# A change to a kernel

A Trainium2 kernel in Tile. Each change is traced through the code before it is run; then its result is given, and at the end why.

## The inputs

From the reference program:

~~~python
D_MODEL = 1024
BATCH = 1
SEQ = 256
DEPTH = 1
N_MIXERS = 4
NORM_EPS = 1e-6
NEG_INF = -1e30
F32 = jnp.float32
MOBA_HEADS = 16
MOBA_HEAD_DIM = D_MODEL // MOBA_HEADS
MOBA_BLOCK = 256
MOBA_TOPK = 3
MOBA_Q_CHUNK = 16
RWKV_HEAD_DIM = 64
RWKV_HEADS = D_MODEL // RWKV_HEAD_DIM
RWKV_DECAY_LORA = 64
RWKV_AAA_LORA = 64
RWKV_GATE_LORA = 160
RWKV_GN_EPS = 64e-5
RWKV_N_MIX = 6
SSD_D_INNER = 2 * D_MODEL
SSD_HEAD_DIM = 64
SSD_HEADS = SSD_D_INNER // SSD_HEAD_DIM
SSD_GROUPS = 4
SSD_STATE = 128
SSD_CONV = 4
SSD_CHUNK = 128
SSD_CONV_DIM = SSD_D_INNER + 2 * SSD_GROUPS * SSD_STATE
SSD_IN_DIM = SSD_D_INNER + SSD_CONV_DIM + SSD_HEADS
SSD_NORM_EPS = 1e-5
CONF_KERNEL = 31
CONF_LN_EPS = 1e-5
D_FF = 2816
FFN_CONV = 3
HEAD_DIM = 64
N_SB_HEADS = 8
N_FOX_HEADS = 8
SB_WIDTH = N_SB_HEADS * HEAD_DIM
FOX_WIDTH = N_FOX_HEADS * HEAD_DIM
MIX_WIDTH = SB_WIDTH + FOX_WIDTH
IN_WIDTH = 3 * SB_WIDTH + 3 * FOX_WIDTH + N_FOX_HEADS
BLOCK_Q = 128
N_MOD = 9
EPS = 1e-6
def setup_inputs(seed=0):
    out = dict(first_inputs(seed))
    for name, value in second_inputs(seed + 1).items():
        if name != "x":
            out[name + "_2"] = value
    return out
def setup_inputs(seed=0):
    import zlib
    import numpy as np
    out = dict(_drawn_inputs(seed))
    spreads = {}
    factors = {'norm_mix': 6.647,
     'norm_ffn': 3.605,
     'ffn_conv_b': 6.878,
     'b_mod_2': 3.667,
     'g_ffn1_2': 6.365,
     'g_mix_2': 4.587,
     'g_q_2': 8.0,
     'g_k_2': 8.0,
     'g_ffn2_2': 7.975}
    for name, (base, spread) in spreads.items():
        noise = np.random.default_rng([zlib.crc32(name.encode()), seed]).standard_normal(out[name].shape)
        drawn = base * np.exp(spread * noise) if base else spread * noise
        out[name] = jnp.asarray(drawn.astype(out[name].dtype))
    for name, factor in factors.items():
        out[name] = (out[name] * factor).astype(out[name].dtype)
    return out
~~~

## The kernel

This version passes the check below.

~~~python
from contextlib import ExitStack
import numpy as np
import concourse.bass as bass
import concourse.tile as tile
from concourse import mybir
from concourse.masks import make_identity
from concourse._compat import with_exitstack
F32 = mybir.dt.float32
F32R = mybir.dt.float32r
AF = mybir.ActivationFunctionType
ALU = mybir.AluOpType
AX = mybir.AxisListType
P = 128
T = 256
D = 1024
KT = D // P
NJ = 2816 // P
NPAIR = 8
PC = 1024
EPS = 1e-6
BIG = float(2.0**100)
def _stream():
    s = []
    for w in ("a", "b"):
        qk = [[(w, "q", p), (w, "k", p)] for p in range(NPAIR)]
        s += qk[0] + qk[1] + [(w, "v", i) for i in range(4)]
        for p in range(2, NPAIR):
            s += qk[p]
            if p == V1_AT[w] + 2:
                s += [(w, "v", i) for i in range(4, 8)]
        s += [(w, "o", p) for p in range(NPAIR)]
        for f in ("0", "1") if w == "a" else ("2",):
            s += [(f, "g", 0), (f, "u", 0)]
            for j in range(1, NJ):
                s += [(f, "g", j), (f, "u", j), (f, "d", j - 1)]
            s.append((f, "d", NJ - 1))
    return s
V1_AT = {"a": 2, "b": 0}
PIECES = _stream()
NPIECES = len(PIECES)
PER_LOAD = 2
SB_FOX = [0, 4, 1, 5, 2, 6, 3, 7]
VEC = {}
_off = 0
for _n, _w in (("nm", 8), ("nf", 8), ("nfin", 8), ("g1", 8), ("gm", 8), ("g2", 8), ("bmod", 72),
               ("gq", 4), ("gk", 4), ("cw0", 44), ("cw1", 44), ("cw2", 44), ("cb", 44), ("bf", 1)):
    VEC[_n] = (_off, _w)
    _off += _w
NVEC = _off
@with_exitstack
def block_kernel(ctx: ExitStack, tc: tile.TileContext, xT, vec, crep, wstream, wf, wmod, out):
    nc = tc.nc
    act, dve, pool, pe = nc.scalar, nc.vector, nc.gpsimd, nc.tensor
    const = ctx.enter_context(tc.tile_pool(name="const", bufs=1))
    work = ctx.enter_context(tc.tile_pool(name="work", bufs=2))
    wpool = ctx.enter_context(tc.tile_pool(name="wpool", bufs=3))
    psum = ctx.enter_context(tc.tile_pool(name="psum", bufs=4, space=bass.MemoryType.PSUM))
    uid = [0]
    def nm(s):
        uid[0] += 1
        return f"{s}_{uid[0]}"
    def bank():
        return psum.tile([P, 512], F32, tag="rot", name=nm("rot"), bufs=4)
    def acc_bank(i):
        return psum.tile([P, 512], F32, tag=f"acc{i}", name=nm("acc"), bufs=1)
    def accs():
        return [acc_bank(i) for i in range(4)]
    def wt(n=512):
        return work.tile([P, 512], F32, tag="w", name=nm("w"), bufs=8)[:, 0:n]
    def rt(n=384):
        return work.tile([P, 384], F32R, tag="r", name=nm("r"), bufs=12)[:, 0:n]
    def f32(ap):
        return ap.bitcast(F32)
    def mm(o, lhsT, rhs, start=False, stop=False):
        pe.matmul(o, lhsT, rhs, start=start, stop=stop, skip_group_check=True)
    def mm3(o, sh, sl, mh, ml, start=False, stop=False):
        mm(o, sh, mh, start=start)
        mm(o, sh, ml)
        mm(o, sl, mh, stop=stop)
    x = const.tile([P, KT, T], F32, tag="x", name="x")
    for i in range(4):
        act.dma_start(x[:, 2 * i : 2 * i + 2], xT[:, 2 * i : 2 * i + 2])
    vecs = const.tile([P, NVEC], F32, tag="vecs", name="vecs")
    act.dma_start(vecs, vec)
    def vcol(name, i=0, n=1):
        o = VEC[name][0] + i
        return vecs[:, o : o + n]
    index_of = {pc: i for i, pc in enumerate(PIECES)}
    raw, hi, lo = {}, {}, {}
    LOAD_AHEAD, SPLIT_AHEAD = 6, 4
    state = {"loaded": 0, "split": 0}
    def load_to(i):
        while state["loaded"] <= min(i, NPIECES - 1):
            n = state["loaded"]
            k = min(PER_LOAD, NPIECES - n)
            t = wpool.tile([P, PER_LOAD * PC], F32, tag="w32", name=nm("w32"), bufs=4)
            nc.sync.dma_start(t[:, : k * PC], wstream[:, n * PC : (n + k) * PC])
            for i_ in range(k):
                raw[PIECES[n + i_]] = t[:, i_ * PC : (i_ + 1) * PC]
            state["loaded"] += k
    def split_to(i):
        while state["split"] <= min(i, NPIECES - 1):
            pc = PIECES[state["split"]]
            load_to(state["split"])
            h = wpool.tile([P, PC], F32R, tag="wh", name=nm("wh"), bufs=6)
            l = wpool.tile([P, PC], F32R, tag="wl", name=nm("wl"), bufs=6)
            act.copy(h, raw[pc])
            dve.tensor_tensor(out=l, in0=raw[pc], in1=f32(h), op=ALU.subtract)
            hi[pc], lo[pc] = h, l
            state["split"] += 1
    def weights(pc):
        i = index_of[pc]
        load_to(i + LOAD_AHEAD)
        split_to(i + SPLIT_AHEAD)
        return hi[pc], lo[pc]
    load_to(3)
    wfs = const.tile([P, KT, 8], F32, tag="wfs", name="wfs")
    act.dma_start(wfs, wf)
    def big(tag, dt):
        return const.tile([P, 1536], dt, tag=tag, name=nm(tag), bufs=1)
    vh, vl = [None, None], [None, None]
    def v_alloc():
        for i in range(2):
            for lst, tag in ((vh, "va" if i == 0 else "vb"), (vl, "vc" if i == 0 else "vd")):
                lst[i] = big(tag, F32R).rearrange("p (t a f) -> p t a f", t=2, a=4)
                pool.memset(f32(lst[i][:, :, :, 64:128]), 0.0)
    ident = const.tile([P, P], F32, tag="ident", name="ident")
    make_identity(nc, ident)
    identr = const.tile([P, P], F32R, tag="identr", name="identr")
    dve.tensor_copy(identr, ident)
    ones = const.tile([P, P], F32, tag="ones", name="ones")
    pool.memset(ones, 1.0)
    mhalf = const.tile([P, 8], F32, tag="mhalf", name="mhalf")
    pool.memset(mhalf, -0.5)
    cmask = const.tile([P, 384], F32, tag="cmask", name="cmask")
    pool.memset(cmask, 0.0)
    for o in (0, 256):
        pool.affine_select(out=cmask[:, o : o + P], in_=cmask[:, o : o + P], compare_op=ALU.is_ge,
                           fill=BIG, base=0, pattern=[[-1, P]], channel_multiplier=1)
    tmp = wt(384)
    pool.memset(tmp, 0.0)
    for o in (0, 256):
        pool.affine_select(out=tmp[:, o : o + P], in_=tmp[:, o : o + P], compare_op=ALU.is_gt,
                           fill=-BIG, base=0, pattern=[[1, P]], channel_multiplier=-1)
    smask = const.tile([P, 384], F32R, tag="smask", name="smask")
    dve.tensor_copy(smask, tmp)
    tmp2 = wt(256)
    pool.memset(tmp2, -1.0)
    pool.affine_select(out=tmp2[:, 0:P], in_=tmp2[:, 0:P], compare_op=ALU.is_ge,
                       fill=0.0, base=0, pattern=[[-1, P]], channel_multiplier=1)
    ntri = const.tile([P, 256], F32R, tag="ntri", name="ntri")
    dve.tensor_copy(ntri, tmp2)
    ctri = const.tile([P, 256], F32, tag="ctri", name="ctri")
    pool.memset(ctri, 1.0)
    pool.affine_select(out=ctri[:, 0:P], in_=ctri[:, 0:P], compare_op=ALU.is_ge,
                       fill=0.0, base=0, pattern=[[1, P]], channel_multiplier=-1)
    hsel = const.tile([P, 2], F32, tag="hsel", name="hsel")
    pool.memset(hsel, 1.0)
    pool.affine_select(out=hsel[:, 0:1], in_=hsel[:, 0:1], compare_op=ALU.is_ge,
                       fill=0.0, base=63, pattern=[[0, 1]], channel_multiplier=-1)
    pool.affine_select(out=hsel[:, 1:2], in_=hsel[:, 1:2], compare_op=ALU.is_ge,
                       fill=0.0, base=-64, pattern=[[0, 1]], channel_multiplier=1)
    fsel = const.tile([P, 8], F32R, tag="fsel", name="fsel")
    tmp3 = wt(8)
    pool.memset(tmp3, 0.0)
    for b in (0, -32):
        pool.affine_select(out=tmp3, in_=tmp3, compare_op=ALU.not_equal, fill=1.0, base=b,
                           pattern=[[-1, 8]], channel_multiplier=1)
    dve.tensor_copy(fsel, tmp3)
    ftr = const.tile([P, T], F32R, tag="ftr", name="ftr")
    pool.memset(f32(ftr), 0.0)
    lf40 = const.tile([P, 2, 40], F32, tag="lf40", name="lf40")
    pool.memset(lf40, 0.0)
    hh = const.tile([P, KT, T], F32R, tag="hh", name="hh")
    hl = const.tile([P, KT, T], F32R, tag="hl", name="hl")
    osto = const.tile([P, 2, NPAIR, T], F32R, tag="osto", name="osto")
    modacc = const.tile([P, 72], F32, tag="modacc", name="modacc")
    mod = const.tile([P, 72], F32, tag="mod", name="mod")
    cst = {}
    mstate = {"loaded": 0, "done": 0}
    def mod_start(limit):
        mstate["limit"] = limit
        cst["c"] = big("vd", F32)[:, 0:D]
        act.dma_start(cst["c"], crep)
        act.activation(cst["c"], cst["c"], AF.Silu)
    def mod_load(to):
        while mstate["loaded"] < min(to, mstate["limit"]):
            i = mstate["loaded"]
            raw[("m", i)] = big(("va", "vb", "vc")[i % 3], F32)[:, 0:D]
            nc.sync.dma_start(raw[("m", i)], wmod[:, i])
            mstate["loaded"] += 1
    def mod_steps(k):
        for _ in range(k):
            i = mstate["done"]
            if i >= 72:
                return
            mod_load(i + 3)
            tc.keep_in_program_order(
                dve.scalar_tensor_tensor(out=raw[("m", i)], in0=raw[("m", i)], scalar=1.0, in1=cst["c"],
                                         op0=ALU.mult, op1=ALU.mult, accum_out=modacc[:, i : i + 1]))
            mstate["done"] += 1
    gm = {}
    def mod_vectors(s, gname):
        o = 24 * s
        dve.tensor_tensor(out=mod[:, o : o + 16], in0=modacc[:, o : o + 16],
                          in1=vcol("bmod", o, 16), op=ALU.add)
        a = const.tile([P, 8], F32, tag=f"ga{s}", name=f"ga{s}")
        dve.scalar_tensor_tensor(out=a, in0=mod[:, o + 8 : o + 16], scalar=1.0, in1=vcol(gname, 0, 8),
                                 op0=ALU.add, op1=ALU.mult)
        gm[s] = (a, mod[:, o : o + 8])
    def mod_gate(s, f):
        o = 24 * s + 16
        dve.tensor_tensor(out=mod[:, o : o + 8], in0=modacc[:, o : o + 8],
                          in1=vcol("bmod", o, 8), op=ALU.add)
        g = const.tile([P, 8], F32, tag=f"gate{s}", name=f"gate{s}")
        dve.tensor_scalar(g, mod[:, o : o + 8], 1.0, f, op0=ALU.add, op1=ALU.mult)
        return g
    def sumsq(b, col, k, scale=1.0):
        sq = wt(T)
        act.activation(sq, x[:, k], AF.Square, scale=scale)
        for i in range(2):
            mm(b[:, col + i : col + i + 1], sq[:, i * P : (i + 1) * P], ones[:, 0:1],
               start=(k == 0 and i == 0 and col == 0), stop=(k == KT - 1))
    def spread(rs):
        dg = wt(T).rearrange("p (i q) -> p i q", i=2)
        r = bank()
        for i in range(2):
            dve.tensor_scalar(dg[:, i], ones, rs[:, i : i + 1], None, op0=ALU.mult)
            pe.transpose(r[:, i * P : (i + 1) * P], dg[:, i], ident)
        row = work.tile([P, T], F32, tag="row", name=nm("row"))
        act.copy(row, r[:, 0:T])
        return row
    def rstd(s):
        u = work.tile([P, 2], F32, tag="nu", name=nm("nu"))
        dve.tensor_scalar(u, s, 1.0 / D, EPS, op0=ALU.mult, op1=ALU.add)
        r = work.tile([P, 2], F32, tag="nr", name=nm("nr"))
        pool.tensor_tensor(out=r, in0=u, in1=mhalf[:, 0:2], op=ALU.pow)
        return r
    def raw_tiles(g):
        for k in range(KT):
            raw_tile(k, g)
    def raw_tile(k, g):
        act.activation(hh[:, k], x[:, k], AF.Copy, scale=g[:, k : k + 1])
        dve.scalar_tensor_tensor(out=hl[:, k], in0=x[:, k], scalar=g[:, k : k + 1], in1=f32(hh[:, k]),
                                 op0=ALU.mult, op1=ALU.subtract)
    def apply_norm(row, g, shift):
        for k in range(KT):
            t = wt(T)
            dve.scalar_tensor_tensor(out=t, in0=x[:, k], scalar=g[:, k : k + 1], in1=row,
                                     op0=ALU.mult, op1=ALU.mult)
            if shift is None:
                act.copy(hh[:, k], t)
                dve.tensor_tensor(out=hl[:, k], in0=t, in1=f32(hh[:, k]), op=ALU.subtract)
            else:
                act.activation(hh[:, k], t, AF.Identity, bias=shift[:, k : k + 1])
                dve.scalar_tensor_tensor(out=hl[:, k], in0=t, scalar=shift[:, k : k + 1],
                                         in1=f32(hh[:, k]), op0=ALU.add, op1=ALU.subtract)
    def shift_pair(shift):
        if shift is None:
            return None
        sp = const.tile([P, KT, 2], F32R, tag="shp", name=nm("shp"))
        act.copy(sp[:, :, 0], shift)
        dve.tensor_tensor(out=sp[:, :, 1], in0=shift, in1=f32(sp[:, :, 0]), op=ALU.subtract)
        return sp
    def shift_product(sp, pa, pb):
        if sp is None:
            return None
        b = bank()
        for s, pc in enumerate((pa, pb)):
            wh, wl = weights(pc)
            o = b[:, 2 * s : 2 * s + 2]
            for k in range(KT):
                c = slice(k * P, (k + 1) * P)
                mm(o, wh[:, c], sp[:, k], start=(s == 0 and k == 0))
                mm(o, wl[:, c], sp[:, k], stop=(k == KT - 1))
        cs = work.tile([P, 2], F32, tag="cs", name=nm("cs"))
        dve.tensor_reduce(cs, b[:, 0:4].rearrange("p (s c) -> p s c", s=2), axis=AX.X, op=ALU.add)
        return cs
    def late_norm(b, row, cs):
        u = wt()
        for s in range(2):
            dve.tensor_tensor(out=u[:, s * T : (s + 1) * T], in0=b[:, s * T : (s + 1) * T], in1=row, op=ALU.mult)
        if cs is not None:
            for s in range(2):
                dve.tensor_scalar(u[:, s * T : (s + 1) * T], u[:, s * T : (s + 1) * T], cs[:, s : s + 1], None,
                                  op0=ALU.add)
        return u
    def begin(g, shift, units, row_fn=None):
        sp = shift_pair(shift)
        cs = [shift_product(sp, *u) for u in units]
        if row_fn is None:
            b = bank()
            for k in range(KT):
                sumsq(b, 0, k)
            row_fn = lambda: spread(rstd(b[:, 0:2]))
        bs = [bank(), bank()]
        two_tiles(bs[0], *units[0])
        row = row_fn()
        two_tiles(bs[1], *units[1])
        apply_norm(row, g, shift)
        return [late_norm(b, row, c) for b, c in zip(bs, cs)]
    def add_to_x(acc, gate, then=None):
        for m in range(KT):
            a = acc[m // 2][:, (m % 2) * T : (m % 2) * T + T]
            if gate is None:
                dve.tensor_tensor(out=x[:, m], in0=a, in1=x[:, m], op=ALU.add)
            else:
                dve.scalar_tensor_tensor(out=x[:, m], in0=a, scalar=gate[:, m : m + 1], in1=x[:, m],
                                         op0=ALU.mult, op1=ALU.add)
            if m % 2 and then is not None:
                then(m - 1)
                then(m)
    def proj_back(acc, pc, ah, al, first, last):
        wh, wl = weights(pc)
        for m in range(KT):
            o = acc[m // 2][:, (m % 2) * T : (m % 2) * T + T]
            c = slice(m * P, (m + 1) * P)
            mm3(o, wh[:, c], wl[:, c], ah, al, start=(first and m % 2 == 0), stop=last)
    def two_tiles(b, pa, pb):
        ws = (weights(pa), weights(pb))
        for k in range(KT):
            c = slice(k * P, (k + 1) * P)
            for s in range(2):
                mm3(b[:, s * T : (s + 1) * T], ws[s][0][:, c], ws[s][1][:, c], hh[:, k], hl[:, k],
                    start=(k == 0 and s == 0), stop=(k == KT - 1))
    def ffn(f, g, shift, per_unit, row_fn=None):
        us = begin(g, shift, [((f, "g", j), (f, "u", j)) for j in range(2)], row_fn)
        acc = accs()
        pend = None
        for j in range(NJ):
            if j < 2:
                b = us[j]
            else:
                b = bank()
                two_tiles(b, (f, "g", j), (f, "u", j))
            a, sg, ah, al = wt(T), wt(T), rt(T), rt(T)
            if f == "0":
                cc = wt().rearrange("p (s t) -> p s t", s=2)
                for s in range(2):
                    act.activation(cc[:, s], b[:, s * T : (s + 1) * T], AF.Identity,
                                   bias=vcol("cb", s * NJ + j), scale=vcol("cw2", s * NJ + j))
                for s in range(2):
                    for tap in (1, 2):
                        dve.scalar_tensor_tensor(
                            out=cc[:, s, tap:], in0=b[:, s * T : (s + 1) * T - tap],
                            scalar=vcol(f"cw{2 - tap}", s * NJ + j), in1=cc[:, s, tap:],
                            op0=ALU.mult, op1=ALU.add)
                act.activation(sg, cc[:, 0], AF.Silu)
                dve.tensor_tensor(out=a, in0=sg, in1=cc[:, 1], op=ALU.mult)
            else:
                act.activation(sg, b[:, 0:T], AF.Silu)
                dve.tensor_tensor(out=a, in0=b[:, T : 2 * T], in1=sg, op=ALU.mult)
            act.copy(ah, a)
            dve.tensor_tensor(out=al, in0=a, in1=f32(ah), op=ALU.subtract)
            per_unit(j)
            if pend is not None:
                proj_back(acc, (f, "d", j - 1), *pend, first=(j == 1), last=False)
            pend = (ah, al)
        proj_back(acc, (f, "d", NJ - 1), *pend, first=False, last=True)
        return acc
    def v_chunk(w, c):
        bs = [bank(), bank()]
        for i in range(4):
            wh, wl = weights((w, "v", 4 * c + i))
            for kk in range(2):
                k = 2 * i + kk
                r = slice(kk * 512, (kk + 1) * 512)
                for t in range(2):
                    o = bs[t]
                    tk = slice(t * P, (t + 1) * P)
                    mm(o, hh[:, k, tk], wh[:, r], start=(k == 0))
                    mm(o, hh[:, k, tk], wl[:, r])
                    mm(o, hl[:, k, tk], wh[:, r], stop=(k == KT - 1))
        for t in range(2):
            src = bs[t].rearrange("p (a s f) -> p a s f", a=4, s=2)
            for s in range(2):
                oh = vh[c][:, t, :, s * 128 : s * 128 + 64]
                ol = vl[c][:, t, :, s * 128 : s * 128 + 64]
                act.copy(oh, src[:, :, s])
                dve.tensor_tensor(out=ol, in0=src[:, :, s], in1=f32(oh), op=ALU.subtract)
    def qk_tiles(w, p):
        b = bank()
        two_tiles(b, (w, "q", p), (w, "k", p))
        return b
    def qk_tile_pair():
        return (work.tile([P, 2, T], F32R, tag="qkh", name=nm("qkh"), bufs=3),
                work.tile([P, 2, T], F32R, tag="qkl", name=nm("qkl"), bufs=3))
    def qk_plain(b, scale):
        qh, ql = qk_tile_pair()
        act.activation(qh[:, 0], b[:, 0:T], AF.Copy, scale=scale)
        act.copy(qh[:, 1], b[:, T : 2 * T])
        dve.scalar_tensor_tensor(out=ql[:, 0], in0=b[:, 0:T], scalar=scale, in1=f32(qh[:, 0]),
                                 op0=ALU.mult, op1=ALU.subtract)
        dve.tensor_tensor(out=ql[:, 1], in0=b[:, T : 2 * T], in1=f32(qh[:, 1]), op=ALU.subtract)
        return qh, ql
    def qk_normed(b, fp, gq, gk):
        sq, qk = wt(), wt()
        act.activation(sq, b, AF.Square)
        act.copy(qk, b)
        s = bank()
        for c in range(4):
            mm(s[:, 2 * c : 2 * c + 2], sq[:, c * P : (c + 1) * P], hsel, start=(c == 0), stop=True)
        u = work.tile([P, 8], F32, tag="hu", name=nm("hu"))
        dve.tensor_scalar(u, s[:, 0:8], 1.0 / 64, EPS, op0=ALU.mult, op1=ALU.add)
        r = work.tile([P, 8], F32, tag="hr", name=nm("hr"))
        pool.tensor_tensor(out=r, in0=u, in1=mhalf, op=ALU.pow)
        re = wt().rearrange("p (c f) -> p c f", c=8)
        dve.tensor_copy(re, r.unsqueeze(2).to_broadcast([P, 8, 64]))
        rb = bank()
        for c in range(4):
            pe.transpose(rb[:, c * P : (c + 1) * P], re[:, 2 * c : 2 * c + 2].rearrange("p a b -> p (a b)"), ident)
        for i, g in ((0, gq), (1, gk)):
            dve.scalar_tensor_tensor(out=qk[:, i * T : (i + 1) * T], in0=qk[:, i * T : (i + 1) * T],
                                     scalar=g[:, fp : fp + 1], in1=rb[:, i * T : (i + 1) * T],
                                     op0=ALU.mult, op1=ALU.mult)
        qh, ql = qk_tile_pair()
        act.copy(qh.rearrange("p a b -> p (a b)"), qk)
        dve.tensor_tensor(out=ql.rearrange("p a b -> p (a b)"), in0=qk,
                          in1=f32(qh.rearrange("p a b -> p (a b)")), op=ALU.subtract)
        return qh, ql
    def rows(s):
        return slice(64 * s, 64 * s + 64)
    att = {"n": 0, "late": False}
    def att_bank():
        if att["late"]:
            return bank()
        att["n"] += 1
        return acc_bank(att["n"] % 4)
    def softmax_scores(qk):
        qh, ql = qk
        bs = [att_bank(), att_bank()]
        for t, (o, n) in enumerate(((0, P), (P, T))):
            tk = slice(t * P, (t + 1) * P)
            for i, (sq, sk) in enumerate(((qh, qh), (qh, ql), (ql, qh))):
                for s in range(2):
                    r = rows(s)
                    mm(bs[s][:, o : o + n], sq[r, 0, tk], sk[r, 1, 0:n], start=(t == 0 and i == 0), stop=(i == 2))
        return bs
    def softmax_probs(b, fq=None, fk=None):
        if fk is not None:
            mm(b[:, 0:P], fk, ftr[:, 0:P])
            mm(b[:, P:384], fk, ftr[:, 0:T], stop=True)
        sm = wt(384)
        mn = work.tile([P, 2], F32, tag="mn", name=nm("mn"), bufs=4)
        for t, (o, n) in enumerate(((0, P), (P, T))):
            dve.tensor_tensor_reduce(sm[:, o : o + n], b[:, o : o + n], cmask[:, o : o + n], 1.0, 3.0e38,
                                     ALU.add, ALU.min, mn[:, t : t + 1])
        if fq is not None:
            mz = work.tile([P, 2], F32, tag="mz", name=nm("mz"), bufs=4)
            pool.tensor_tensor(out=mz, in0=mn, in1=fq, op=ALU.subtract)
            mn = work.tile([P, 2], F32, tag="mn2", name=nm("mn2"), bufs=4)
            pool.tensor_tensor(out=mn, in0=mz, in1=fq, op=ALU.add)
        pr = wt(384)
        sums = work.tile([P, 2], F32, tag="sums", name=nm("sums"), bufs=4)
        for t, (o, n) in enumerate(((0, P), (P, T))):
            act.activation(pr[:, o : o + n], sm[:, o : o + n], AF.Exp, bias=mn[:, t : t + 1], scale=-1.0,
                           accum_out=sums[:, t : t + 1])
        rs = work.tile([P, 2], F32, tag="rs", name=nm("rs"), bufs=4)
        dve.reciprocal(rs, sums)
        for t, (o, n) in enumerate(((0, P), (P, T))):
            dve.tensor_scalar(pr[:, o : o + n], pr[:, o : o + n], rs[:, t : t + 1], None, op0=ALU.mult)
        return pr
    def probs_transposed(pr):
        b = att_bank()
        pe.transpose(b[:, 0:P], pr[:, 0:P], ident)
        pe.transpose(b[:, P : 2 * P], pr[:, P : 2 * P], ident)
        pe.transpose(b[:, 2 * P : 3 * P], pr[:, 2 * P : 3 * P], ident)
        return split384(b[:, 0:384])
    def split384(src):
        ph, pl = rt(), rt()
        act.copy(ph, src)
        dve.tensor_tensor(out=pl, in0=src, in1=f32(ph), op=ALU.subtract)
        return ph, pl
    def stick_scores(qk):
        qh, ql = qk
        bs = [att_bank(), att_bank()]
        for t, (o, n, q0) in enumerate(((0, T, 0), (T, P, P))):
            tk = slice(t * P, (t + 1) * P)
            for i, (sk, sq) in enumerate(((qh, qh), (qh, ql), (ql, qh))):
                for s in range(2):
                    r = rows(s)
                    mm(bs[s][:, o : o + n], sk[r, 1, tk], sq[r, 0, q0:T], start=(t == 0 and i == 0))
        out_ = []
        for b in bs:
            mm(b[:, 0:384], identr, smask)
            az = wt(384)
            act.activation(az, b[:, 0:384], AF.Abs)
            act.activation(az, az, AF.Exp, scale=-1.0)
            act.activation(az, az, AF.Ln, bias=1.0)
            dve.scalar_tensor_tensor(out=az, in0=b[:, 0:384], scalar=0.0, in1=az, op0=ALU.max, op1=ALU.add)
            out_.append((b, split384(az)))
        return out_
    def stick_weights(b, v):
        for u in v:
            mm(b[:, 0:384], ntri[:, 0:P], u)
            mm(b[:, P : 2 * P], ntri[:, P : 2 * P], u[:, T:384], stop=(u is v[1]))
        w = wt(384)
        act.activation(w, b[:, 0:384], AF.Exp)
        return split384(w)
    def attend(pts, pair):
        c, a = pair // 4, pair % 4
        b = bank()
        for s, (ph, pl) in enumerate(pts):
            cs = slice(64 * s, 64 * s + 128)
            mm3(b[:, 0:T], vh[c][:, 0, a, cs], vl[c][:, 0, a, cs], ph[:, 0:T], pl[:, 0:T], start=(s == 0))
            mm3(b[:, P:T], vh[c][:, 1, a, cs], vl[c][:, 1, a, cs], ph[:, T:384], pl[:, T:384], stop=(s == 1))
        oh, ol = osto[:, 0, pair], osto[:, 1, pair]
        act.copy(oh, b[:, 0:T])
        dve.tensor_tensor(out=ol, in0=b[:, 0:T], in1=f32(oh), op=ALU.subtract)
        return oh, ol
    def attention(w, g, shift, order, qk_fn, score_fn, prob_fn, extra):
        att["late"] = False
        us = begin(g, shift, [((w, "q", p), (w, "k", p)) for p in range(2)])
        qk = {p: qk_fn(p, us[p]) for p in range(2)}
        v_chunk(w, 0)
        extra()
        pend = None
        for p in range(NPAIR):
            if p == 6:
                att["late"] = True
                acc = accs()
            sc = score_fn(p, qk.pop(p))
            if pend is not None:
                attend(pend, order[p - 1])
            if p + 2 < NPAIR:
                b = bank()
                two_tiles(b, (w, "q", p + 2), (w, "k", p + 2))
                qk[p + 2] = qk_fn(p + 2, b)
            else:
                for i in range(2):
                    o = 2 * (p - 6) + i
                    proj_back(acc, (w, "o", o), osto[:, 0, order[o]], osto[:, 1, order[o]], first=(o == 0), last=False)
            if p == V1_AT[w]:
                v_chunk(w, 1)
            pend = prob_fn(p, sc)
        for o in (4, 5):
            proj_back(acc, (w, "o", o), osto[:, 0, order[o]], osto[:, 1, order[o]], first=False, last=False)
        attend(pend, order[7])
        for o in (6, 7):
            proj_back(acc, (w, "o", o), osto[:, 0, order[o]], osto[:, 1, order[o]], first=False, last=(o == 7))
        return acc
    def moba(g):
        return attention(
            "a", g, None, list(range(NPAIR)),
            lambda p, b: qk_plain(b, -0.125),
            lambda p, qk: [softmax_probs(b) for b in softmax_scores(qk)],
            lambda p, pr: [probs_transposed(t) for t in pr],
            lambda: None)
    def forget_prefix():
        wfh = work.tile([P, KT, 8], F32R, tag="wfh", name="wfh", bufs=1)
        wfl = work.tile([P, KT, 8], F32R, tag="wfl", name="wfl", bufs=1)
        act.copy(wfh, wfs)
        dve.tensor_tensor(out=wfl, in0=wfs, in1=f32(wfh), op=ALU.subtract)
        b = bank()
        for k in range(KT):
            mm3(b[0:8, 0:T], wfh[:, k], wfl[:, k], hh[:, k], hl[:, k], start=(k == 0), stop=(k == KT - 1))
        y = work.tile([8, T], F32, tag="fy", name="fy", bufs=1)
        e = work.tile([8, T], F32, tag="fe", name="fe", bufs=1)
        bf = vcol("bf")[0:8]
        act.activation(e, b[0:8, 0:T], AF.Abs, bias=bf)
        dve.tensor_scalar(y, b[0:8, 0:T], bf, 0.0, op0=ALU.add, op1=ALU.min)
        act.activation(e, e, AF.Exp, scale=-1.0)
        act.activation(e, e, AF.Ln, bias=1.0)
        dve.tensor_tensor(out=y, in0=y, in1=e, op=ALU.subtract)
        t = bank()
        for i in range(2):
            pe.transpose(t[:, 8 * i : 8 * i + 8], y[:, i * P : (i + 1) * P], ident[0:8, 0:8])
        for c in (0, 32):
            dve.tensor_copy(lf40[:, :, c : c + 8], t[:, 0:16].rearrange("p (i h) -> p i h", i=2))
        f = bank()
        mm(f[:, 0:8], ctri[:, 0:P], lf40[:, 0, 0:8], start=True, stop=True)
        mm(f[:, 8:16], ctri[:, P:T], lf40[:, 0, 0:8])
        mm(f[:, 8:16], ctri[:, 0:P], lf40[:, 1, 0:8], stop=True)
        fq = work.tile([P, 2, 8], F32, tag="fq", name="fq", bufs=1)
        dve.tensor_copy(fq.rearrange("p i h -> p (i h)"), f[:, 0:16])
        g = bank()
        mm(g[0:40, 0:T], lf40[:, 0], ctri, start=True)
        mm(g[0:40, P:T], lf40[:, 1], ctri[:, 0:P], stop=True)
        th = work.tile([40, T], F32R, tag="fth", name="fth", bufs=1)
        act.copy(th, g[0:40, 0:T])
        act.copy(ftr[0:8], g[0:8, 0:T])
        dve.tensor_tensor(out=ftr[32:40], in0=g[32:40, 0:T], in1=f32(th[32:40]), op=ALU.subtract)
        return fq
    def mixer(g, shift):
        gq = const.tile([P, 4], F32, tag="gqs", name="gqs")
        dve.tensor_scalar(gq, vcol("gq", 0, 4), -0.125, None, op0=ALU.mult)
        gk = vcol("gk", 0, 4)
        fq = []
        def qk_fn(p, b):
            h = SB_FOX[p]
            return qk_plain(b, 0.125) if h < 4 else qk_normed(b, h - 4, gq, gk)
        def score_fn(p, qk):
            h = SB_FOX[p]
            if h < 4:
                return stick_scores(qk)
            bs = softmax_scores(qk)
            hs = [2 * (h - 4) + s for s in range(2)]
            return [softmax_probs(bs[s], fq[0][:, :, hs[s]], fsel[:, hs[s] : hs[s] + 1].to_broadcast([P, P]))
                    for s in range(2)]
        def prob_fn(p, sc):
            if SB_FOX[p] < 4:
                return [stick_weights(*t) for t in sc]
            return [probs_transposed(t) for t in sc]
        return attention("b", g, shift, SB_FOX, qk_fn, score_fn, prob_fn, lambda: fq.append(forget_prefix()))
    raw_tiles(vcol("nm", 0, 8))
    v_alloc()
    acc = moba(vcol("nm", 0, 8))
    add_to_x(acc, None, lambda m: raw_tile(m, vcol("nf", 0, 8)))
    mod_start(64)
    def steps(j0, j1, total):
        n = j1 - j0 + 1
        return lambda j: mod_steps((j - j0 + 1) * total // n - (j - j0) * total // n) if j0 <= j <= j1 else None
    acc = ffn("0", vcol("nf", 0, 8), None, steps(2, 18, 16))
    mod_vectors(0, "g1")
    gfg = const.tile([P, 8], F32, tag="gfg", name="gfg")
    dve.tensor_tensor(out=gfg, in0=gm[0][0], in1=vcol("nfin", 0, 8), op=ALU.mult)
    add_to_x(acc, None, lambda m: raw_tile(m, gfg))
    rows12 = []
    def joint_rows():
        b = rows12[0]
        r1 = rstd(b[:, 0:2])
        u2 = work.tile([P, 2], F32, tag="u2", name="u2", bufs=1)
        dve.tensor_tensor(out=u2, in0=r1, in1=r1, op=ALU.mult)
        dve.tensor_tensor(out=u2, in0=b[:, 2:4], in1=u2, op=ALU.mult)
        r2 = rstd(u2)
        r12 = work.tile([P, 2], F32, tag="r12", name="r12", bufs=1)
        dve.tensor_tensor(out=r12, in0=r2, in1=r1, op=ALU.mult)
        rows12.append(spread(r1))
        return spread(r12)
    rows12.append(bank())
    for k in range(KT):
        sumsq(rows12[0], 0, k)
        sumsq(rows12[0], 2, k, scale=vcol("nfin", k))
    def finish_first_block(j):
        if j == 1:
            for k in range(KT):
                dve.scalar_tensor_tensor(out=x[:, k], in0=x[:, k], scalar=vcol("nfin", k), in1=rows12[1],
                                         op0=ALU.mult, op1=ALU.mult)
        steps(2, 21, 48)(j)
    acc = ffn("1", gfg, gm[0][1], finish_first_block, joint_rows)
    gate = mod_gate(0, 0.5)
    mod_vectors(1, "gm")
    add_to_x(acc, gate, lambda m: raw_tile(m, gm[1][0]))
    v_alloc()
    acc = mixer(*gm[1])
    gate = mod_gate(1, 1.0)
    mod_vectors(2, "g2")
    add_to_x(acc, gate, lambda m: raw_tile(m, gm[2][0]))
    mod_start(72)
    acc = ffn("2", *gm[2], steps(3, 18, 8))
    gate = mod_gate(2, 0.5)
    add_to_x(acc, gate, lambda m: nc.sync.dma_start(out[:, m - 1 : m + 1], x[:, m - 1 : m + 1]) if m % 2 else None)
def _feat(v):
    return np.ascontiguousarray(v.reshape(-1, P).T)
def _cols(w, c0):
    return w[:, c0 : c0 + P].reshape(KT, P, P).transpose(1, 0, 2).reshape(P, PC)
def layout(inputs):
    g = {k: np.asarray(v) for k, v in inputs.items()}
    xT = np.ascontiguousarray(g["x"][0].T.reshape(KT, P, T).transpose(1, 0, 2))
    cw = g["ffn_conv_w"][0]
    bf = np.zeros((P, 1), np.float32)
    bf[0:8, 0] = g["b_f_2"][0]
    vec = np.concatenate(
        [_feat(g["norm_mix"][0]), _feat(g["norm_ffn"][0]), _feat(g["norm_final"]), _feat(g["g_ffn1_2"][0]),
         _feat(g["g_mix_2"][0]), _feat(g["g_ffn2_2"][0]), _feat(g["b_mod_2"][0]), _feat(g["g_q_2"][0].reshape(-1)),
         _feat(g["g_k_2"][0].reshape(-1)), _feat(cw[0]), _feat(cw[1]), _feat(cw[2]), _feat(g["ffn_conv_b"][0]), bf],
        axis=1)
    crep = np.ascontiguousarray(np.broadcast_to(g["c_2"][0], (P, D)))
    wqkv, wo = g["moba_w_qkv"][0], g["moba_w_o"][0]
    win, wo2 = g["w_in_2"][0], g["w_o_2"][0]
    up0 = g["ffn_w_up"][0]
    ff = {
        "0": (up0[:, : NJ * P], up0[:, NJ * P :], g["ffn_w_down"][0]),
        "1": (g["w1_gate_2"][0], g["w1_up_2"][0], g["w1_down_2"][0]),
        "2": (g["w2_gate_2"][0], g["w2_up_2"][0], g["w2_down_2"][0]),
    }
    def vpiece(w, c0, i):
        return w[2 * i * P : (2 * i + 2) * P, c0 : c0 + 512].reshape(2, P, 512).transpose(1, 0, 2).reshape(P, PC)
    def piece(pc):
        w, kind, i = pc
        if w == "a":
            if kind == "v":
                return vpiece(wqkv, 2 * D + 512 * (i // 4), i % 4)
            if kind == "o":
                return wo[i * P : (i + 1) * P]
            return _cols(wqkv, (0 if kind == "q" else D) + i * P)
        if w == "b":
            if kind == "v":
                return vpiece(win, 1024 + 1536 * (i // 4), i % 4)
            h = SB_FOX[i]
            if kind == "o":
                return wo2[h * P : (h + 1) * P]
            base = (0 if kind == "q" else 512) + (h * P if h < 4 else 1536 + (h - 4) * P)
            return _cols(win, base)
        gate, up, down = ff[w]
        if kind == "d":
            return down[i * P : (i + 1) * P]
        return _cols(gate if kind == "g" else up, i * P)
    ws = np.empty((P, NPIECES * PC), np.float32)
    for n, pc in enumerate(PIECES):
        ws[:, n * PC : (n + 1) * PC] = piece(pc)
    wf = np.ascontiguousarray(win[:, 3072:3080].reshape(KT, P, 8).transpose(1, 0, 2))
    wmod = np.ascontiguousarray(g["w_mod_2"][0].T.reshape(72, P, D).transpose(1, 0, 2))
    return {"xT": xT, "vec": np.ascontiguousarray(vec), "crep": crep, "wstream": ws, "wf": wf, "wmod": wmod}
def kernel(**inputs):
    import concourse.bacc as _bacc
    import concourse.tile as _tile
    from concourse import mybir as _mybir
    from concourse.bass_utils import run_bass_kernel_spmd as _run
    nc = _bacc.Bacc("TRN2", target_bir_lowering=False, num_devices=1)
    arrays, args = {}, []
    for name, a in layout(inputs).items():
        arrays[f"in_{name}_dram"] = a
        args.append(nc.dram_tensor(f"in_{name}_dram", a.shape, _mybir.dt.from_np(a.dtype), kind="ExternalInput").ap())
    args.append(nc.dram_tensor("out_0_dram", (P, KT, T), _mybir.dt.float32, kind="ExternalOutput").ap())
    with _tile.TileContext(nc) as tc:
        block_kernel(tc, *args)
    r = _run(nc, [arrays], core_ids=[0])
    got = r.results[0]["out_0_dram"]
    return np.ascontiguousarray(got.transpose(2, 1, 0).reshape(1, T, D))
~~~

## The check

Each version is built for the chip and then run in the instruction-level simulator with its race detector on. The run must end, and the outputs must be finite and agree with the reference within bounds. A version can fail by a data race, a semaphore race, a deadlock, NaN or inf, wrong values, a read of memory that it has not written, or a refusal by the build. The simulator fills memory that was never written with NaN and refuses most reads of bytes that still belong to an earlier tile. Tile gives a tile its slot at its first write; tiles of one tag take their slots in the order in which the code first writes them, while other ready work may be reordered; a deadlock over slots is found when the kernel is built.

## Change 1, to the kernel above

~~~diff
--- before.py
+++ after.py
@@ -30,11 +30,13 @@
                 s += [(w, "v", i) for i in range(4, 8)]
         s += [(w, "o", p) for p in range(NPAIR)]
         for f in ("0", "1") if w == "a" else ("2",):
-            s += [(f, "g", 0), (f, "u", 0)]
-            for j in range(1, NJ):
-                s += [(f, "g", j), (f, "u", j), (f, "d", j - 1)]
-            s.append((f, "d", NJ - 1))
+            for j in range(NJ):
+                s += [(f, "g", j), (f, "u", j)]
+                if j >= LAG:
+                    s.append((f, "d", j - LAG))
+            s += [(f, "d", j) for j in range(NJ - LAG, NJ)]
     return s
+LAG = 2
 V1_AT = {"a": 2, "b": 0}
 PIECES = _stream()
 NPIECES = len(PIECES)
@@ -87,7 +89,7 @@
         return vecs[:, o : o + n]
     index_of = {pc: i for i, pc in enumerate(PIECES)}
     raw, hi, lo = {}, {}, {}
-    LOAD_AHEAD, SPLIT_AHEAD = 6, 4
+    LOAD_AHEAD, SPLIT_AHEAD, SPLIT_DELAY = 6, 4, 100
     state = {"loaded": 0, "split": 0}
     def load_to(i):
         while state["loaded"] <= min(i, NPIECES - 1):
@@ -102,10 +104,13 @@
         while state["split"] <= min(i, NPIECES - 1):
             pc = PIECES[state["split"]]
             load_to(state["split"])
+            pr = tc.cur_priority
+            tc.cur_priority = pr + SPLIT_DELAY
             h = wpool.tile([P, PC], F32R, tag="wh", name=nm("wh"), bufs=6)
             l = wpool.tile([P, PC], F32R, tag="wl", name=nm("wl"), bufs=6)
             act.copy(h, raw[pc])
             dve.tensor_tensor(out=l, in0=raw[pc], in1=f32(h), op=ALU.subtract)
+            tc.cur_priority = pr
             hi[pc], lo[pc] = h, l
             state["split"] += 1
     def weights(pc):
@@ -171,8 +176,8 @@
     pool.memset(f32(ftr), 0.0)
     lf40 = const.tile([P, 2, 40], F32, tag="lf40", name="lf40")
     pool.memset(lf40, 0.0)
-    hh = const.tile([P, KT, T], F32R, tag="hh", name="hh")
-    hl = const.tile([P, KT, T], F32R, tag="hl", name="hl")
+    hh = const.tile([P, KT, T + 2], F32R, tag="hh", name="hh")
+    hl = const.tile([P, KT, T + 2], F32R, tag="hl", name="hl")
     osto = const.tile([P, 2, NPAIR, T], F32R, tag="osto", name="osto")
     modacc = const.tile([P, 72], F32, tag="modacc", name="modacc")
     mod = const.tile([P, 72], F32, tag="mod", name="mod")
@@ -215,12 +220,14 @@
         g = const.tile([P, 8], F32, tag=f"gate{s}", name=f"gate{s}")
         dve.tensor_scalar(g, mod[:, o : o + 8], 1.0, f, op0=ALU.add, op1=ALU.mult)
         return g
-    def sumsq(b, col, k, scale=1.0):
-        sq = wt(T)
-        act.activation(sq, x[:, k], AF.Square, scale=scale)
-        for i in range(2):
-            mm(b[:, col + i : col + i + 1], sq[:, i * P : (i + 1) * P], ones[:, 0:1],
-               start=(k == 0 and i == 0 and col == 0), stop=(k == KT - 1))
+    def sumsq(b, rhs_fn):
+        for k in range(KT):
+            sq = wt(T)
+            act.activation(sq, x[:, k], AF.Square)
+            r = rhs_fn(k)
+            n = r.shape[1]
+            for i in range(2):
+                mm(b[:, i * n : i * n + n], sq[:, i * P : (i + 1) * P], r, start=(k == 0 and i == 0), stop=(k == KT - 1))
     def spread(rs):
         dg = wt(T).rearrange("p (i q) -> p i q", i=2)
         r = bank()
@@ -240,8 +247,8 @@
         for k in range(KT):
             raw_tile(k, g)
     def raw_tile(k, g):
-        act.activation(hh[:, k], x[:, k], AF.Copy, scale=g[:, k : k + 1])
-        dve.scalar_tensor_tensor(out=hl[:, k], in0=x[:, k], scalar=g[:, k : k + 1], in1=f32(hh[:, k]),
+        act.activation(hh[:, k, 0:T], x[:, k], AF.Copy, scale=g[:, k : k + 1])
+        dve.scalar_tensor_tensor(out=hl[:, k, 0:T], in0=x[:, k], scalar=g[:, k : k + 1], in1=f32(hh[:, k, 0:T]),
                                  op0=ALU.mult, op1=ALU.subtract)
     def apply_norm(row, g, shift):
         for k in range(KT):
@@ -249,56 +256,41 @@
             dve.scalar_tensor_tensor(out=t, in0=x[:, k], scalar=g[:, k : k + 1], in1=row,
                                      op0=ALU.mult, op1=ALU.mult)
             if shift is None:
-                act.copy(hh[:, k], t)
-                dve.tensor_tensor(out=hl[:, k], in0=t, in1=f32(hh[:, k]), op=ALU.subtract)
+                act.copy(hh[:, k, 0:T], t)
+                dve.tensor_tensor(out=hl[:, k, 0:T], in0=t, in1=f32(hh[:, k, 0:T]), op=ALU.subtract)
             else:
-                act.activation(hh[:, k], t, AF.Identity, bias=shift[:, k : k + 1])
-                dve.scalar_tensor_tensor(out=hl[:, k], in0=t, scalar=shift[:, k : k + 1],
-                                         in1=f32(hh[:, k]), op0=ALU.add, op1=ALU.subtract)
-    def shift_pair(shift):
-        if shift is None:
-            return None
-        sp = const.tile([P, KT, 2], F32R, tag="shp", name=nm("shp"))
-        act.copy(sp[:, :, 0], shift)
-        dve.tensor_tensor(out=sp[:, :, 1], in0=shift, in1=f32(sp[:, :, 0]), op=ALU.subtract)
-        return sp
-    def shift_product(sp, pa, pb):
-        if sp is None:
-            return None
-        b = bank()
-        for s, pc in enumerate((pa, pb)):
-            wh, wl = weights(pc)
-            o = b[:, 2 * s : 2 * s + 2]
+                act.activation(hh[:, k, 0:T], t, AF.Identity, bias=shift[:, k : k + 1])
+                dve.scalar_tensor_tensor(out=hl[:, k, 0:T], in0=t, scalar=shift[:, k : k + 1],
+                                         in1=f32(hh[:, k, 0:T]), op0=ALU.add, op1=ALU.subtract)
+    def begin(g, shift, units, rhs_fn=None, row_fn=None):
+        n = T if shift is None else T + 2
+        if shift is not None:
+            for i in range(2):
+                act.copy(hh[:, :, T + i], shift)
+                dve.tensor_tensor(out=hl[:, :, T + i], in0=shift, in1=f32(hh[:, :, T + i]), op=ALU.subtract)
+        sb_ = bank()
+        sumsq(sb_, rhs_fn or (lambda k: ones[:, 0:1]))
+        us = []
+        row = None
+        for i, unit in enumerate(units):
+            bs = [acc_bank(2 * i), acc_bank(2 * i + 1)]
+            ws = [weights(pc) for pc in unit]
             for k in range(KT):
                 c = slice(k * P, (k + 1) * P)
-                mm(o, wh[:, c], sp[:, k], start=(s == 0 and k == 0))
-                mm(o, wl[:, c], sp[:, k], stop=(k == KT - 1))
-        cs = work.tile([P, 2], F32, tag="cs", name=nm("cs"))
-        dve.tensor_reduce(cs, b[:, 0:4].rearrange("p (s c) -> p s c", s=2), axis=AX.X, op=ALU.add)
-        return cs
-    def late_norm(b, row, cs):
-        u = wt()
-        for s in range(2):
-            dve.tensor_tensor(out=u[:, s * T : (s + 1) * T], in0=b[:, s * T : (s + 1) * T], in1=row, op=ALU.mult)
-        if cs is not None:
+                for s in range(2):
+                    mm3(bs[s][:, 0:n], ws[s][0][:, c], ws[s][1][:, c], hh[:, k, 0:n], hl[:, k, 0:n],
+                        start=(k == 0), stop=(k == KT - 1))
+            if row is None:
+                row = row_fn(sb_) if row_fn else spread(rstd(sb_[:, 0:2]))
+            u = wt()
             for s in range(2):
-                dve.tensor_scalar(u[:, s * T : (s + 1) * T], u[:, s * T : (s + 1) * T], cs[:, s : s + 1], None,
-                                  op0=ALU.add)
-        return u
-    def begin(g, shift, units, row_fn=None):
-        sp = shift_pair(shift)
-        cs = [shift_product(sp, *u) for u in units]
-        if row_fn is None:
-            b = bank()
-            for k in range(KT):
-                sumsq(b, 0, k)
-            row_fn = lambda: spread(rstd(b[:, 0:2]))
-        bs = [bank(), bank()]
-        two_tiles(bs[0], *units[0])
-        row = row_fn()
-        two_tiles(bs[1], *units[1])
+                h = u[:, s * T : (s + 1) * T]
+                dve.tensor_tensor(out=h, in0=bs[s][:, 0:T], in1=row, op=ALU.mult)
+                if shift is not None:
+                    dve.tensor_scalar(h, h, bs[s][:, T : T + 1], None, op0=ALU.add)
+            us.append(u)
         apply_norm(row, g, shift)
-        return [late_norm(b, row, c) for b, c in zip(bs, cs)]
+        return us
     def add_to_x(acc, gate, then=None):
         for m in range(KT):
             a = acc[m // 2][:, (m % 2) * T : (m % 2) * T + T]
@@ -323,10 +315,9 @@
             for s in range(2):
                 mm3(b[:, s * T : (s + 1) * T], ws[s][0][:, c], ws[s][1][:, c], hh[:, k], hl[:, k],
                     start=(k == 0 and s == 0), stop=(k == KT - 1))
-    def ffn(f, g, shift, per_unit, row_fn=None):
-        us = begin(g, shift, [((f, "g", j), (f, "u", j)) for j in range(2)], row_fn)
-        acc = accs()
-        pend = None
+    def ffn(f, g, shift, per_unit, rhs_fn=None, row_fn=None):
+        us = begin(g, shift, [((f, "g", j), (f, "u", j)) for j in range(2)], rhs_fn, row_fn)
+        pend = {}
         for j in range(NJ):
             if j < 2:
                 b = us[j]
@@ -353,10 +344,13 @@
             act.copy(ah, a)
             dve.tensor_tensor(out=al, in0=a, in1=f32(ah), op=ALU.subtract)
             per_unit(j)
-            if pend is not None:
-                proj_back(acc, (f, "d", j - 1), *pend, first=(j == 1), last=False)
-            pend = (ah, al)
-        proj_back(acc, (f, "d", NJ - 1), *pend, first=False, last=True)
+            pend[j] = (ah, al)
+            if j == LAG:
+                acc = accs()
+            if j >= LAG:
+                proj_back(acc, (f, "d", j - LAG), *pend.pop(j - LAG), first=(j == LAG), last=False)
+        for j in range(NJ - LAG, NJ):
+            proj_back(acc, (f, "d", j), *pend.pop(j), first=False, last=(j == NJ - 1))
         return acc
     def v_chunk(w, c):
         bs = [bank(), bank()]
@@ -553,7 +547,7 @@
         dve.tensor_tensor(out=wfl, in0=wfs, in1=f32(wfh), op=ALU.subtract)
         b = bank()
         for k in range(KT):
-            mm3(b[0:8, 0:T], wfh[:, k], wfl[:, k], hh[:, k], hl[:, k], start=(k == 0), stop=(k == KT - 1))
+            mm3(b[0:8, 0:T], wfh[:, k], wfl[:, k], hh[:, k, 0:T], hl[:, k, 0:T], start=(k == 0), stop=(k == KT - 1))
         y = work.tile([8, T], F32, tag="fy", name="fy", bufs=1)
         e = work.tile([8, T], F32, tag="fe", name="fe", bufs=1)
         bf = vcol("bf")[0:8]
@@ -615,29 +609,28 @@
     gfg = const.tile([P, 8], F32, tag="gfg", name="gfg")
     dve.tensor_tensor(out=gfg, in0=gm[0][0], in1=vcol("nfin", 0, 8), op=ALU.mult)
     add_to_x(acc, None, lambda m: raw_tile(m, gfg))
+    gf2 = const.tile([P, KT, 2], F32, tag="gf2", name="gf2")
+    pool.memset(gf2[:, :, 0], 1.0)
+    pool.tensor_tensor(out=gf2[:, :, 1], in0=vcol("nfin", 0, 8), in1=vcol("nfin", 0, 8), op=ALU.mult)
     rows12 = []
-    def joint_rows():
-        b = rows12[0]
-        r1 = rstd(b[:, 0:2])
+    def joint_rows(b):
+        s1 = b[:, 0:4].rearrange("p (i n) -> p i n", i=2)
+        r1 = rstd(s1[:, :, 0])
         u2 = work.tile([P, 2], F32, tag="u2", name="u2", bufs=1)
         dve.tensor_tensor(out=u2, in0=r1, in1=r1, op=ALU.mult)
-        dve.tensor_tensor(out=u2, in0=b[:, 2:4], in1=u2, op=ALU.mult)
+        dve.tensor_tensor(out=u2, in0=s1[:, :, 1], in1=u2, op=ALU.mult)
         r2 = rstd(u2)
         r12 = work.tile([P, 2], F32, tag="r12", name="r12", bufs=1)
         dve.tensor_tensor(out=r12, in0=r2, in1=r1, op=ALU.mult)
         rows12.append(spread(r1))
         return spread(r12)
-    rows12.append(bank())
-    for k in range(KT):
-        sumsq(rows12[0], 0, k)
-        sumsq(rows12[0], 2, k, scale=vcol("nfin", k))
     def finish_first_block(j):
         if j == 1:
             for k in range(KT):
-                dve.scalar_tensor_tensor(out=x[:, k], in0=x[:, k], scalar=vcol("nfin", k), in1=rows12[1],
+                dve.scalar_tensor_tensor(out=x[:, k], in0=x[:, k], scalar=vcol("nfin", k), in1=rows12[0],
                                          op0=ALU.mult, op1=ALU.mult)
         steps(2, 21, 48)(j)
-    acc = ffn("1", gfg, gm[0][1], finish_first_block, joint_rows)
+    acc = ffn("1", gfg, gm[0][1], finish_first_block, lambda k: gf2[:, k], joint_rows)
     gate = mod_gate(0, 0.5)
     mod_vectors(1, "gm")
     add_to_x(acc, gate, lambda m: raw_tile(m, gm[1][0]))
~~~

### Trace

1. The hunks, in order.
- `_stream`, `LAG = 2`: each `d` piece moves two units behind its `g`/`u` pair; stream indices change.
- `SPLIT_DELAY = 100` and `split_to`: priority raised around the writes of tags `wh`, `wl`.
- `hh`, `hl`: shape `[P, KT, T]` becomes `[P, KT, T + 2]`, so a row of `k` holds 258 elements.
- `sumsq`: loops over `k` itself; rhs comes from `rhs_fn`, width `n` is 1 or 2; one `rot` bank.
- `raw_tile`, `apply_norm`: writes sliced to `0:T`.
- `shift_pair`, `shift_product`, `late_norm` removed; `begin` writes columns 256 and 257 and uses PSUM tags `acc0` to `acc3`.
- `ffn`: `pend` becomes a dict; `accs()` moves to `j == LAG`.
- `forget_prefix`: rhs sliced to `0:T`.
- `gf2` `[128, 8, 2]` on GpSimd; `joint_rows(b)`; `rows12[1]` becomes `rows12[0]`.

2. Does every user of `hh`/`hl` take the new width into account? The users:
- `raw_tile`, `apply_norm`, `forget_prefix`: `0:T`, 256 columns.
- `begin`: `hh[:, k, 0:n]` against `bs[s][:, 0:n]`, both 256 or both 258.
- `v_chunk`: `hh[:, k, tk]`, with `tk` either `0:128` or `128:256`.
- `two_tiles`, which the diff keeps as context: `mm3(b[:, s * T : (s + 1) * T], ws[s][0][:, c], ws[s][1][:, c], hh[:, k], hl[:, k], ...)`.

The last one has no slice. `hh[:, k]` is now `[128, 258]`, and the output is `b[:, 0:256]` for `s = 0` and `b[:, 256:512]` for `s = 1`, each `[128, 256]`.

3. Which operand is the 258-wide one? `mm3(o, sh, sl, mh, ml)` issues `mm(o, sh, mh)`, and `mm(o, lhsT, rhs)` calls `pe.matmul(o, lhsT, rhs, ...)`. So `hh[:, k]` is the moving operand and the `[128, 128]` weight slice is stationary. The Trainium skill, "TensorE: Matmul & The Clock Gate", states that a matmul computes the transposed stationary operand times the moving one, feeding one moving column per cycle and giving one result column each. The product is `[128, 258]`; the destination names 256 columns. Operand and output disagree in the free size, so the instruction is ill-formed as written.

4. Is `two_tiles` still reached? `begin` no longer calls it. `attention` does: at `p = 0`, `p + 2 < NPAIR` holds, so `b = bank()` and `two_tiles(b, (w, "q", 2), (w, "k", 2))` run, for `w = "a"` in `moba`. Its first matmul, `k = 0, s = 0`, pairs `hh[:, 0]` (258) with `b[:, 0:256]`. The same holds up to `p = 5`, and in `ffn` for `j = 2` to `21`. The mismatch depends on no schedule and is present while the kernel is being traced.

5. What do columns 256 and 257 hold at that point? Their only writers are `act.copy(hh[:, :, T + i], shift)` and the `hl` subtract beside it, under `if shift is not None`. `moba` passes `None` as shift, and `ffn("0", ..., None, ...)` does too. The first write comes in `ffn("1", gfg, gm[0][1], ...)`. A matmul that did stream 258 columns in `moba` would read never-written bytes. This is a second fault at the same line, behind the shape fault. The builder's matmul check is not printed.

6. Are the matmuls in `begin` legal before that point? In `moba`, `n = 256`; each of four tiles has its own bank, `acc0`/`acc1` for unit 0 and `acc2`/`acc3` for unit 1, with `start=(k == 0)` once per bank. With a shift, `n = 258`: 1032 bytes, under the 2 KiB bank limit in the Trainium skill, "PSUM — Partial Sum Buffer". Column 256 accumulates `Wh·sh + Wh·sl + Wl·sh`, read as the pointer scalar `bs[s][:, T : T + 1]` by a DVE op whose tensor input is in SBUF. The arithmetic matches the removed `shift_product`.

7. Do the `acc` slots deadlock? Each tag has `bufs=1`. The tiles of `begin` follow the previous `acc`, which `add_to_x` reads and frees, depending on finished projections and, where one is passed, on `gate`. They are freed by `dve.tensor_tensor(out=h, in0=bs[s][:, 0:T], in1=row, ...)`, which needs `row`; `spread` uses a `rot` bank, not an `acc` one. `att_bank()` and `accs()` at `j == 2` come later in the code. That chain has no cycle.

8. Does `sumsq` keep two groups in one bank correct? Only `k == 0 and i == 0` has `start`; group `i = 1` writes column 1 (or columns 2:4 for `n = 2`), finds bits clear, and overwrites. With `gf2`, columns are `[Σx², Σx²g²]` for token half 0 and the same for half 1; `s1[:, :, 0]` picks columns 0 and 2, `s1[:, :, 1]` picks 1 and 3. `gf2` is written in SBUF by two GpSimd ops before `ffn("1")`. `rows12` now gets one append, inside `joint_rows`, before `finish_first_block(1)` reads `rows12[0]`. Tag `row` has two slots for `spread(r1)` and `spread(r12)`, both live, which fits.

9. Does the stream order match the calls? For one FFN, relative indices are g0=0, u0=1, g1=2, u1=3, g2=4, u2=5, d0=6, g3=7. At `j = 2`, `two_tiles` uses 4 and 5, then `proj_back` uses `d0`=6; at `j = 21`, `d19`; the tail takes `d20`, `d21`, with `last` on 21. The count is 44 + 20 + 2 = 66, as before. `weights(1)` splits up to index 5: six `wh` tiles in six slots, and index 6 takes the slot of index 0 once unit 0's matmuls end. Use order equals stream order.

10. Does `pend` fit tag `r`? At most three pairs are live, `j - 2` to `j`: 6 of 12 slots. `first=(j == LAG)` starts each bank at even `m` exactly once.

11. Priority and space. `tc.cur_priority` only shifts scheduling; the Trainium skill does not say anything of it, and its definition is not printed. It is touched earlier in tracing than step 4; a failure there would also be at build. SBUF grows by 2 × 8 × 2 × 4 = 128 bytes plus 64 for `gf2`, while `shp` and `cs` go.

12. Weighing. The certain fault is in `two_tiles`: a 258-column moving operand against a 256-column PSUM output, first met at `p = 0` of `moba` during the build. The read of unwritten columns 256 and 257 ranks second, since it needs the instruction to be emitted and run. The other hunks close. The forecast is that the build refuses the matmul for its mismatched operand shape.

Verdict before the run: the build refuses it (chance of passing: 2 in 100).

### Result

The version was refused by the build.

~~~text
AssertionError: matmul output free dimension mismatch: expected 258 (rhs free dimension), but got 256
  line 521, in attention: two_tiles(b, (w, "q", p + 2), (w, "k", p + 2))
  line 316, in two_tiles: mm3(b[:, s * T : (s + 1) * T], ws[s][0][:, c], ws[s][1][:, c], hh[:, k], hl[:, k],
  line 79, in mm3: mm(o, sh, mh, start=start)
  line 77, in mm: pe.matmul(o, lhsT, rhs, start=start, stop=stop, skip_group_check=True)
~~~

## Trying a fix

Steps 2 to 4 found this fault. The 258 is the width of `hh[:, k]` as `rhs`; the 256 is the width of `b[:, s * T : (s + 1) * T]`. Both moving operands of `two_tiles` need `0:T`; the `T + 2` columns stay for `begin`.

~~~diff
--- before.py
+++ after.py
@@ -314,5 +314,5 @@
             c = slice(k * P, (k + 1) * P)
             for s in range(2):
-                mm3(b[:, s * T : (s + 1) * T], ws[s][0][:, c], ws[s][1][:, c], hh[:, k], hl[:, k],
+                mm3(b[:, s * T : (s + 1) * T], ws[s][0][:, c], ws[s][1][:, c], hh[:, k, 0:T], hl[:, k, 0:T],
                     start=(k == 0 and s == 0), stop=(k == KT - 1))
     def ffn(f, g, shift, per_unit, rhs_fn=None, row_fn=None):
~~~

Both moving operands become 256 columns wide, matching each half of the bank, and `moba` no longer touches the unwritten columns 256 and 257. The slices add no tile and no space. What remains is what the early refusal hid: the `acc` tags reused by `begin`, the raised `tc.cur_priority`, and the PSUM pointer scalar `bs[s][:, T : T + 1]`. Their slot orders close on paper, so a pass is likely. Chance of passing: 85 in 100.

The patched version passed the check.

The run confirms that slicing both moving operands in `two_tiles` cures the fault. It adds no order and gives up no part of the change. Widening the output instead would not do: two halves of 258 columns exceed the 512 of `bank()`. The slot orders, `tc.cur_priority` and the PSUM pointer scalar passed only together with the rest, so no hunk is proven alone; the patched version was not run on a chip.

## Why change 1 failed

The rule that decides the case comes from the message: a matmul output's free dimension must here equal that of its `rhs`. Before the change the unsliced operands in `two_tiles` obeyed it, because `hh` and `hl` were `[P, KT, T]` and each row of `k` held exactly as many columns as one half of the output bank.

On a chip. The build refuses this version, so no program exists and nothing reaches a chip.

The trace in hindsight. One sentence of step 6 is inexact: the arithmetic does not fully match the removed `shift_product`, which also summed the small term `Wl·sl` that `mm3` leaves out; the patched version stays within bounds without it. Step 7 is incomplete where `shift` is not `None`: the `acc` tiles of `begin` are then also read by the `dve.tensor_scalar` that takes `bs[s][:, T : T + 1]`, so the `tensor_tensor` alone does not free them. That reader needs only the finished `h` and the same tile, so the chain still has no cycle. Steps 2 to 4 hold and decided the case. Step 5 noted that the builder's matmul check was not printed; the message supplies its rule. The second fault of step 5, the read of columns not yet written, was never run, and the slice removes it as well. Step 11 rested on the unprinted `tc.cur_priority`; the patched version passes with it in place. The patched version keeps the code of steps 7 to 10, and their conclusions agree with its pass, though no run tested them singly.

To carry over. When a change widens a tile's last dimension, list every use of the tile, unchanged lines included, and check each unsliced one such as `hh[:, k]` against its partner operand. For a matmul without `DoubleRow`, the `rhs` free size must equal the output's.
